# A change to a kernel

A Trainium2 kernel in Tile. Each change is traced through the code before it is run; then its result is given, and at the end why.

## The inputs

From the reference program:

~~~python
D_MODEL = 1024
BATCH = 1
SEQ = 2048
DEPTH = 1
CHUNK = 64
N_LEFT_CHUNKS = 8
A_HEADS = 8
A_HEAD_DIM = 64
A_WIDTH = A_HEADS * A_HEAD_DIM
REL_CLIP = 128
R_HEADS = 8
R_KEY_DIM = 64
R_VAL_DIM = 128
R_QK_WIDTH = R_HEADS * R_KEY_DIM
R_V_WIDTH = R_HEADS * R_VAL_DIM
ROPE_BASE = 10000.0
NORM_EPS = 1e-6
GN_EPS = 1e-5
NEG_INF = -1e30
IN_SPLITS = (A_WIDTH, A_WIDTH, A_WIDTH, A_WIDTH, R_QK_WIDTH, R_QK_WIDTH, R_V_WIDTH, R_V_WIDTH, D_MODEL, D_MODEL)
IN_WIDTH = 4 * A_WIDTH + 2 * R_QK_WIDTH + 2 * R_V_WIDTH + 2 * D_MODEL
kernel_name = "hybrid_chunk_attn_retention_gated"
_drawn_inputs = setup_inputs
def setup_inputs(seed: int = 0) -> dict:
    key = jax.random.key(seed)
    ks = jax.random.split(key, 10)
    x = jax.random.normal(ks[0], (BATCH, SEQ, D_MODEL), jnp.float32)
    norm_gain = 1.0 + 0.01 * jax.random.normal(ks[1], (DEPTH, D_MODEL), jnp.float32)
    w_in = jax.random.normal(ks[2], (DEPTH, D_MODEL, IN_WIDTH), jnp.float32) * D_MODEL ** -0.5
    rel_bias = 0.5 * jax.random.normal(ks[3], (DEPTH, A_HEADS, 2 * REL_CLIP + 1), jnp.float32)
    gn_gain = 1.0 + 0.01 * jax.random.normal(ks[4], (DEPTH, R_V_WIDTH), jnp.float32)
    w_out_attn = jax.random.normal(ks[5], (DEPTH, A_WIDTH, D_MODEL), jnp.float32) * A_WIDTH ** -0.5
    w_out_ret = jax.random.normal(ks[6], (DEPTH, R_V_WIDTH, D_MODEL), jnp.float32) * R_V_WIDTH ** -0.5
    w_out = jax.random.normal(ks[7], (DEPTH, D_MODEL, D_MODEL), jnp.float32) * D_MODEL ** -0.5
    final_gain = 1.0 + 0.01 * jax.random.normal(ks[8], (D_MODEL,), jnp.float32)
    return {"x": x, "norm_gain": norm_gain, "w_in": w_in, "rel_bias": rel_bias,
            "gn_gain": gn_gain, "w_out_attn": w_out_attn, "w_out_ret": w_out_ret,
            "w_out": w_out, "final_gain": final_gain}
def setup_inputs(seed=0):
    import zlib
    import numpy as np
    out = dict(_drawn_inputs(seed))
    spreads = {}
    factors = {'norm_gain': 7.951, 'rel_bias': 5.108, 'gn_gain': 8.0, 'final_gain': 5.996}
    for name, (base, spread) in spreads.items():
        noise = np.random.default_rng([zlib.crc32(name.encode()), seed]).standard_normal(out[name].shape)
        drawn = base * np.exp(spread * noise) if base else spread * noise
        out[name] = __import__('jax').numpy.asarray(drawn.astype(out[name].dtype))
    for name, factor in factors.items():
        out[name] = (out[name] * factor).astype(out[name].dtype)
    return out
~~~

## The kernel

This version passes the check below. Parts that the changes do not touch are left out, as marked.

~~~python
from collections import deque
from contextlib import ExitStack
import numpy as np
import concourse.bass as bass
import concourse.tile as tile
from concourse import mybir
from concourse._compat import with_exitstack
from concourse.masks import make_identity
F32 = mybir.dt.float32
F32R = mybir.dt.float32r
BF16 = mybir.dt.bfloat16
I32 = mybir.dt.int32
# ... lines 13 to 17 left out
P = 128
SEQ = 2048
DM = 1024
CHUNK = 64
HEADS = 8
HD = 64
DV = 128
B = 512
NB = SEQ // B
T = 256
WIN = 640
ROPE_BASE = 10000.0
NORM_EPS = 1e-6
GN_EPS = 1e-5
MASK = 1e30
RSQRT_MAGIC = 1597463007.0
C_QA, C_KA, C_VA, C_GA = 0, 512, 1024, 1536
C_QR, C_KR, C_VR, C_GR = 2048, 2560, 3072, 4096
C_MA, C_MR = 5120, 6144
ORDERS = {"p": (0, 4, 1, 2, 3, 5, 6), "g": (0, 1, 3, 2, 4, 5, 6)}
ORDERS["h"] = (0, 5, 1, 2, 4, 3, 6)
ORDERS["f"] = LAST = (0, 3, 1, 2, 4, 5, 6)
ORDERS["s"], ORDERS["o"], ORDERS["l"] = (0, 4, 3, 1, 2, 5, 6), (0, 4, 1, 2, 3, 5, 6), (0, 4, 1, 2, 5, 6, 3)
AHEAD = 3
PARTS = 8
RAWS = 3
# ... lines 44 to 50 stand in the diff
PR_BUFS = 4
ATT_FILLS = (1.0, 1.0)
PV_LAG = 3
RET_FILLS = (1.9, 2.2)
# ... lines 55 to 60 stand in the diff
ONE = 31
@with_exitstack
def hybrid_kernel(
    ctx: ExitStack,
    tc: tile.TileContext,
    x: bass.AP,
    norm_gain: bass.AP,
    w_in: bass.AP,
    rel_rev: bass.AP,
    gn_gain: bass.AP,
    w_out_attn: bass.AP,
    w_out_ret: bass.AP,
    w_out: bass.AP,
    final_gain: bass.AP,
    rot_k: bass.AP,
    rot_q: bass.AP,
    dmask: bass.AP,
    kdecay: bass.AP,
    onehot: bass.AP,
    out: bass.AP,
):
    nc = tc.nc
    gammas = [1.0 - 2.0 ** (-5.0 - h) for h in range(HEADS)]
    const = ctx.enter_context(tc.tile_pool(name="const", bufs=1))
    res = ctx.enter_context(tc.tile_pool(name="res", bufs=1))
    wp = ctx.enter_context(tc.tile_pool(name="wp", bufs=1))
    small = ctx.enter_context(tc.tile_pool(name="small", bufs=4))
    ps_acc = ctx.enter_context(tc.tile_pool(name="ps_acc", bufs=4, space=PSUM))
    dram = ctx.enter_context(tc.tile_pool(name="dram", bufs=1, space=DRAM))
    phase = [None]
    epool, xpool = [None], [None]
# ... lines 92 to 95 left out
    def C(name, dt=F32):
        return wp.tile([P, 512], dt, tag="c", bufs=CS, name=name)
    def E(name, dt=F32, shape=(P, 512)):
        return epool[0].tile(list(shape), dt, tag="e", name=name)
    def TR(name):
        return xpool[0].tile([P, 512], F32, tag="tr", name=name)
    def D(name, shape, dt=F32):
        return dram.tile(list(shape), dt, name=name)
    def open_phase(name, e_bufs, tr_bufs=0):
        st = ExitStack()
        phase[0] = st
        epool[0] = st.enter_context(tc.tile_pool(name=f"e_{name}", bufs=e_bufs, reuse_waits="tile"))
        if tr_bufs:
            xpool[0] = st.enter_context(
                tc.tile_pool(name=f"tr_{name}", bufs=tr_bufs, space=PSUM, reuse_waits="tile")
# ... lines 111 to 157 left out
    def rsqrt(v, y, tmp, hv):
# ... lines 159 to 163 left out
        if v.shape[-1] == 1:
# ... lines 165 to 168 left out
        for _ in range(3):
# ... lines 170 to 172 left out
    def split(dst_h, dst_l, src, eng=None):
        act.copy(dst_h, src)
        (eng or dve).tensor_tensor(dst_l, src, r32(dst_h), ALU.subtract)
    PRODUCTS = [(0, "b11", "x"), (4, "t2", "y"), (5, "t3", "v"), (1, "b21", "x"),
                (3, "t1", "z"), (2, "t4", "w"), (6, "b22", "z")]
# ... lines 178 to 187 left out
    def later(n, fn):
        order[0] += 1
        deferred.append((steps[0] + n, order[0], fn, free[0]))
        deferred.sort(key=lambda e: e[:2])
    def emit(at=0):
        _, _, fn, was = deferred.pop(at)
# ... lines 194 to 196 left out
    def put(lag, dst, src):
        later(lag, lambda: dma(dst, src))
    def soon(n, fn):
        later(n, fn) if ahead[0] else fn()
    def flush():
        while at := [n for n, e in enumerate(deferred) if not e[3]]:
            emit(at[0])
    class Chunk:
        def __init__(self, job, c):
            self.job, self.c = job, c
            self.raw, self.parts, self.b = None, {}, None
            self.ps, self.started, self.done, self.got = {}, set(), set(), {}
        def load(self, js=None):
            self.raw = self.raw or []
            for j in range(self.job.kh) if js is None else js:
                raw = wp.tile([P, 4, T], F32, tag="raw", bufs=RAWS, name=f"raw_{self.job.name}_{self.c}_{j}")
                (dma if self.job.resident else act.dma_start)(raw, self.job.stream(self.c, j))
                self.raw.append(raw)
        def half(self, j, c):
            if self.job.paired[self.c]:
                return self.raw[j].rearrange("p k (i h c) -> p k h i c", i=4, h=2)[:, :, c]
            return self.raw[j][:, :, c * P:(c + 1) * P]
        def shaped(self, t):
            return t.rearrange("p k (i c) -> p k i c", i=4) if self.job.paired[self.c] else t
        def make(self, key, src, eng):
            name = f"{self.job.name}_{self.c}_{key}"
            ws = [wp.tile([P, 4, P], F32R, tag="p", bufs=PARTS, name=f"w{i}_{name}") for i in "hl"]
            wh, wl = (self.shaped(w) for w in ws)
            act.copy(wh, src)
            soon(LO_LAG if strict[0] else 0, lambda: eng.tensor_tensor(wl, src, r32(wh), ALU.subtract))
# ... lines 227 to 242 left out
    SUMS_OF = (("t1", "b12", "b11"), ("t2", "b22", "t1"), ("t3", "b12", "b22"), ("t4", "b21", "t2"))
    SUM_AT = {
        "p": {0: ("t1", "t2"), 4: ("t3",), 3: ("t4",)},
        "g": {0: ("t1", "t2"), 2: ("t3",), 6: ("t4",)},
        "f": {0: ("t1", "t2"), 2: ("t3",), 6: ("t4",)},
        "first": {0: ("t1",), 3: ("t2",), 2: ("t3",), 5: ("t4",)},
        "second": {1: ("t1", "t2"), 2: ("t3",), 5: ("t4",)},
        "s": {0: ("t1",), 3: ("t2",), 1: ("t3",), 2: ("t4",)},
        "o": {0: ("t1", "t2"), 4: ("t3",), 3: ("t4",)},
        "l": {0: ("t1", "t2"), 4: ("t3",), 2: ("t4",)},
        "h": {0: ("t1", "t2", "t3"), 5: ("t4",)},
        "loose": {0: ("t1", "t2", "t3"), 3: ("t4",)},
    }
    class Strassen(Chunk):
# ... lines 257 to 259 left out
        def sum(self, dst, one, two, ring=None):
            b = self.b
            if dst in b:
                return
            name = f"{dst}_{self.job.name}_{self.c}"
            t = wp.tile([P, 4, P], F32, tag="t", bufs=SUMS, name=name) if ring is None else \
                ring(name).rearrange("p (k c) -> p k c", k=4)
            b[dst] = self.shaped(t)
            pool.tensor_tensor(b[dst], b[one], b[two], ALU.subtract)
        def before(self):
# ... lines 270 to 272 left out
            for k, q in enumerate(((1, 1), (1, 0), (0, 1), (0, 0)) if last else ((0, 0), (1, 1), (1, 0), (0, 1))):
                later(1 + 3 * k, lambda q=q: load(q))
        def sums(self, n):
            if self.b is None and len(self.raw or ()) == 2:
                self.b = {f"b{j + 1}{c + 1}": self.half(j, c) for j in range(2) for c in range(2)}
            for s in SUMS_OF:
                if s[0] in SUM_AT[self.job.orders[self.c] if strict[0] else "loose"].get(n, ()):
                    early = (self.c >= self.job.front or self.c == 0 and s[0] != "t4") and (
                        self.job.orders[self.c] != "h" or s[0] != "t3")
                    self.sum(*s, None if early else E)
        def prepare(self, n):
            self.sums(n)
            for s in SUMS_OF:
                if s[0] == PRODUCTS[n][1]:
                    self.sum(*s)
            late = pool if n in self.job.lo_pool else dve
            self.make(n, self.b[PRODUCTS[n][1]], late)
# ... lines 290 to 297 left out
        def gather(self, n):
# ... lines 299 to 305 left out
            elif n == 1:
                dve.tensor_tensor(self.u2, ps["y"], self.u2, ALU.add)
            elif n == 2:
                self.u3 = C(f"u3_{name}")
                dve.tensor_tensor(self.u3, ps["v"], self.u2, ALU.add)
            elif n == 3:
                self.epilogue(0, 0, ps["x"], True)
            elif n == 6:
                dve.tensor_tensor(self.u2, ps["z"], self.u2, ALU.add)
                self.epilogue(0, 1, self.u2, False)
            if n in (2, 4) and {2, 4} <= done:
                c22 = C(f"c22_{name}")
                dve.tensor_tensor(c22, ps["z"], self.u3, ALU.add)
                self.epilogue(1, 1, c22, False)
            if n in (2, 4, 5) and {2, 4, 5} <= done:
                dve.tensor_tensor(self.u3, ps["w"], self.u3, ALU.add)
                self.epilogue(1, 0, self.u3, False)
    class Side(Strassen):
        def __init__(self, job, c, a):
            super().__init__(job, c)
            self.a, self.tag = a, f"_{a}"
        def bank(self, name):
            if name not in self.ps:
                self.ps[name] = ACC(f"ps_{self.job.name}_{self.c}_{name}_{self.a}")
            return self.ps[name]
        def epilogue(self, i, j, src, ps):
            self.job.epilogue(self.c, i, j, src, ps, self.a)
    class Rows(Strassen):
        def __init__(self, job, c):
            super().__init__(job, c)
            self.sides = [Side(job, c, a) for a in range(2)]
# ... lines 337 to 386 stand in the diff
            wh, wl = (
                wp.tile([P, 4, P], F32R, tag="p", bufs=PARTS, name=f"w{i}_{name}")
                .rearrange("p k c -> p (k c)").rearrange("p (k c) -> p k c", k=2)
                for i in "hl"
            )
# ... lines 392 to 397 stand in the diff
            wh, wl = self.parts.pop(at)
            for side in self.sides:
                o = side.bank(bank)
                first = bank not in side.started and kk == 0
                for k in range(2):
                    for t in range(2):
                        tok = slice((2 * side.a + t) * P, (2 * side.a + t + 1) * P)
                        rh, rl = (R[m][i][:, 2 * kk + k, tok] for i in range(2))
                        for q, (r, w) in enumerate(((rh, wh), (rh, wl), (rl, wh))):
                            pe.matmul(
                                o[:, t * T:(t + 1) * T], r, w[:, k, :],
                                start=first and k + t + q == 0, stop=kk == 1 and k + t + q == 4,
                                skip_group_check=True,
                            )
                    if k == 0:
                        yield True
                if kk:
                    side.started.add(bank)
                    side.gather(n)
                if side.a == 0:
                    yield True
    class Plain(Chunk):
# ... lines 420 to 422 left out
        def prepare(self, n):
            c, i, j = self.at(n)
            if i == 0:
                self.make((c, j), self.half(j, c), dve)
# ... lines 427 to 437 left out
    class Front(Chunk):
        def prepare(self, n):
# ... lines 440 to 446 left out
            dve.tensor_tensor(ws[1], src, r32(ws[0]), ALU.subtract)
# ... lines 448 to 454 left out
    class Job:
        def __init__(self, name, n, stream, epilogue, lo_pool=(), kh=2, resident=None, before=None, front=0, rows=()):
# ... lines 457 to 459 left out
            self.when = 0 if not resident else 2 * (kh - 1)
            self.lead = 1 if not resident else kh
            kind = lambda c: Plain if resident else Front if name == "p0" and c < front else \
                Rows if c in rows else Strassen
            self.chunks = [kind(c)(self, c) for c in range(n)]
            per = range(4 * kh) if resident else ORDERS[name[0]]
# ... lines 466 to 476 left out
            seq = [(c, k) for c in range(front, n) for k in (
                per if resident else ORDERS[self.orders[c]] if c not in rows else
                [(m, kk) for m in ORDERS["g"] for kk in range(2)])]
# ... lines 480 to 482 left out
                ]
                if name == "p1":
                    seq[1], seq[2] = seq[2], seq[1]
            self.seq = [(self.chunks[c], n) for c, n in seq]
            self.size = 4 * len(self.seq)
    ready = [0]
    seq = []
    def prime(n):
        while ready[0] < min(n, len(seq)):
            _, ch, k = seq[ready[0]]
            ch.prepare(k)
            ready[0] += 1
            if ahead[0] and strict[0] and ready[0] + 1 < len(seq):
                _, ch, k = seq[ready[0] + 1]
                if isinstance(ch, Strassen):
                    ch.sums(k)
    def dense(jobs):
        chunks = [ch for job in jobs for ch in job.chunks]
        following = dict(zip(chunks, chunks[1:]))
        starts = [k for k, (job, ch, n) in enumerate(seq) if isinstance(ch, Plain) and ch.at(n)[2] == 0]
        count, begins = {}, {}
# ... lines 504 to 510 stand in the diff
                sooner.pop(begins[ch] - lead)
        two_.raw, three.raw = [], []
        at = begins[one]
        sooner[at - 9], sooner[at - 6] = (one, [0]), (one, [1])
        first_out = jobs[-1].chunks[0]
        at = begins[first_out]
        for lead in RAW_LEADS:
            sooner.pop(at - lead)
        sooner[at - 8], sooner[at - 5] = (first_out, [0]), (first_out, [1])
        operands = {begins[ch] - 2: ch for ch in begins if ch.job.before}
        for at, (job, ch, n) in enumerate(seq):
            free[0] = job.name[0] == "g"
            count[ch] = count.get(ch, 0) + 1
            if at in sooner:
                ch2, js = sooner[at]
                if ch2.raw is None or js[0]:
                    len(ch2.raw or ()) == js[0] and ch2.load(js)
            if count[ch] == job.when + 1 and ch in following and following[ch].raw is None:
                following[ch].load()
            prime(at + ahead[0] + 1)
            while starts and starts[0] <= at + job.lead:
                _, ch2, n2 = seq[starts.pop(0)]
                ch2.before(n2)
            if at in operands:
                operands[at].before()
            for _ in ch.product(n):
                yield True
                free[0] = job.name[0] == "g"
            for fn in hooks.get((job.name, ch.c, n), ()):
                fn()
            yield True
    def step():
        steps[0] += 1
        while deferred and deferred[0][0] <= steps[0]:
            emit()
        going = next(stream[0], None) is not None
        free[0] = False
        while deferred and not going:
            emit()
        return going
    def fill(n):
        credit[0] += n
# ... lines 553 to 555 left out
    def run_to(n):
        while steps[0] < n and step():
            pass
# ... lines 559 to 566 left out
    def start_up():
        nc.scalar.dma_start(ng, norm_gain.rearrange("o (k p) -> p (o k)", p=P))
        act.mul(ng, ng, DM ** 0.5)
        ch = jobs[0].chunks[:2]
        xa, xb = ([[E(f"x{i}_{t}_{f}") for f in range(2)] for t in range(4)] for i in "ab")
        junks = [C(f"junk_{k}") for k in range(2)]
        raws = [wp.tile([P, 4, T], F32, tag="raw", bufs=RAWS, name=f"raw_f{n}") for n in range(3)]
        for c in jobs[0].chunks[:3]:
            c.raw = []
        left, right = slice(0, P), slice(P, T)
        ch[0].b = {"b11": raws[0][:, :, left], "b12": raws[0][:, :, right],
                   "b21": raws[1][:, :, left], "b22": raws[1][:, :, right]}
        ch[1].b = {"b11": raws[2][:, :, left], "b12": raws[2][:, :, right]}
# ... lines 580 to 582 left out
        def quarter(c, key):
            j, h = int(key[1]) - 1, int(key[2]) - 1
            dma(ch[c].b[key], w_cols(w_in, jobs[0].cols[c], 2, j)[:, :, h * P:(h + 1) * P])
        ss = {i: small.tile([P, 4, 2], F32, tag="ss", bufs=2, name=f"ss_{i}") for i in "ab"}
        nn = {i: [small.tile([P, 4], F32, tag=f"n{v}", bufs=2, name=f"n{v}_{i}") for v in range(4)] for i in "ab"}
        def squares(xs, i, t, on_dve=False):
            for f in range(2):
                junk = junks[on_dve].bitcast(BF16)[:, 512 * f:512 * f + 512]
                if on_dve:
                    dve.tensor_tensor_reduce(
                        junk, xs[t][f], xs[t][f], 1.0, 0.0, ALU.mult, ALU.add, ss[i][:, t, f:f + 1]
                    )
                else:
                    act.activation(junk, xs[t][f], AF.Square, accum_out=ss[i][:, t, f:f + 1])
        def chain(i, t0, t1):
            deviation(ss[i][:, t0:t1], *(n[:, t0:t1] for n in nn[i]))
        def scale(xs, i, t, f, on_act=False):
            r = nn[i][0][:, t:t + 1]
            if on_act:
                act.mul(xs[t][f], xs[t][f], r)
            else:
                dve.tensor_scalar(xs[t][f], xs[t][f], r, None, ALU.mult)
        def turn(ps, k, xs, f, ts=range(4)):
            for t in ts:
                pe.transpose(ps[:, t * P:(t + 1) * P], xs[t][f][:, k * P:(k + 1) * P], ident)
        def hi(m, k, ps, g):
            act.activation(R[m][0][:, k, :], ps, AF.Copy, scale=ng[:, g:g + 1])
        def lo(m, k, ps, g):
            dve.scalar_tensor_tensor(
                R[m][1][:, k, :], ps, ng[:, g:g + 1], r32(R[m][0][:, k, :]), ALU.mult, ALU.subtract
            )
        for i in range(2):
            ch[1].b[f"b2{i + 1}"] = E(f"b2{i + 1}", shape=(P, 4, P))
        for t in range(4):
            rows(xa, 0, t)
        for c in range(2):
            quarter(c, "b11")
            quarter(c, "b12")
        rows(xb, B, 0)
        rows(xb, B, 1)
        for c in range(2):
            quarter(c, "b21")
            quarter(c, "b22")
            rows(xb, B, 2 + c)
        ps = [TR(f"pa0_{k}") for k in range(4)]
        for t0 in (0, 2):
            for t in (t0, t0 + 1):
                squares(xa, "a", t)
            if t0:
                prime(1)
            chain("a", t0, t0 + 2)
            for t in (t0, t0 + 1):
                scale(xa, "a", t, 0, t == 3)
            for k in range(4):
                turn(ps[k], k, xa, 0, (t0, t0 + 1))
            if not t0:
                for t in (0, 1):
# ... lines 640 to 649 left out
        a11 = [E(f"a11_{k}") for k in range(4)]
        for k in range(4):
            act.activation(a11[k], ps[k], AF.Copy, scale=ng[:, k:k + 1])
# ... lines 653 to 659 left out
        chain("b", 0, 4)
        for k in range(4):
            hi(1, k, ps[k], 4 + k)
            lo(1, k, ps[k], 4 + k)
        prime(6)
        a12 = [E(f"a12_{k}") for k in range(4)]
        run_to(16)
        for f in (0, 1):
            for t in range(4):
                scale(xb, "b", t, f, t % 2)
        prime(8)
        for k in range(4):
            act.activation(a12[k], ps[k], AF.Copy, scale=ng[:, 4 + k:5 + k])
        run_to(24)
        ps = [TR(f"p21_{k}") for k in range(4)]
        for k in range(4):
            turn(ps[k], k, xb, 0)
        for k in range(4):
            hi(6, k, ps[k], k)
            lo(6, k, ps[k], k)
            if k == 1:
                run_to(28)
        run_to(32)
        a21 = [E(f"a21_{k}") for k in range(4)]
        s3 = [E(f"s3_{k}") for k in range(4)]
        for k in range(4):
            act.activation(a21[k], ps[k], AF.Copy, scale=ng[:, k:k + 1])
            dve.scalar_tensor_tensor(s3[k], ps[k], ng[:, k:k + 1], a11[k], ALU.mult, ALU.subtract)
        run_to(36)
        ps = [TR(f"p22_{k}") for k in range(4)]
        for k in range(4):
            turn(ps[k], k, xb, 1)
        for k in range(4):
            hi(2, k, ps[k], 4 + k)
            lo(2, k, ps[k], 4 + k)
        run_to(48)
        s2, s1, s4 = a11, a21, a12
        for k in range(4):
            dve.scalar_tensor_tensor(s2[k], ps[k], ng[:, 4 + k:5 + k], s3[k], ALU.mult, ALU.add)
            pool.tensor_tensor(s4[k], a12[k], s2[k], ALU.subtract)
        for k in range(4):
            dve.scalar_tensor_tensor(s1[k], ps[k], ng[:, 4 + k:5 + k], a21[k], ALU.mult, ALU.add)
            to_parts(4, k, s2[k])
        run_to(52)
        prime(17)
        for k in range(4):
            to_parts(5, k, s3[k])
        run_to(56)
        prime(18)
        for k in range(2):
            to_parts(6, k, s4[k])
        run_to(60)
        for k in range(2, 4):
            to_parts(6, k, s4[k])
        run_to(64)
        prime(19)
        for k in range(4):
            to_parts(3, k, s1[k])
    def second_half(at):
        ss = small.tile([P, 8, 2], F32, tag="ss8", bufs=1, name="ss8")
        rs = small.tile([P, 8], F32, tag="rs8", bufs=1, name="rs8")
# ... lines 721 to 728 left out
        def chain():
            tiny = TR("tiny")
            y = tiny[:, 0:8]
            tmp, v = (small.tile([P, 8], F32, tag=f"{n}8", bufs=1, name=f"{n}8") for n in "tv")
# ... lines 733 to 736 left out
        def piece(k):
            tiles = {}
            def fetch(i, f):
                a = tiles[i, f] = E(f"xs_{k}_{i}_{f}", shape=(P, 4, P))
# ... lines 741 to 757 left out
            def first():
                s1 = tiles["s1"] = E(f"s1_{k}")
                pool.tensor_tensor(s1, tiles[1, 0], tiles[1, 1], ALU.add)
                store(2, tiles[1, 1], 2)
                store(3, s1, 4)
            def second():
                a11 = tiles[0, 0]
                s2 = tiles["s2"] = E(f"s2_{k}")
                dve.tensor_tensor(s2, tiles["s1"], a11, ALU.subtract)
                dve.tensor_tensor(tiles[1, 0], tiles[1, 0], a11, ALU.subtract)
                store(0, a11, 2)
                store(4, s2, 4)
                store(5, tiles[1, 0], 4)
            def third():
                a12 = tiles[0, 1]
                s4 = E(f"s4_{k}")
                pool.tensor_tensor(s4, a12, tiles["s2"], ALU.subtract)
                store(1, a12, 2)
                store(6, s4, 4)
# ... lines 777 to 785 left out
    def refill(m, k, src, lag, low=None):
# ... lines 787 to 789 left out
        later(lag + 2, lambda: (low or dve).tensor_tensor(wl, r32(wl), r32(wh), ALU.subtract))
    def reload(n):
        m, at = PRODUCTS[n][0], LAST.index(n)
# ... lines 793 to 795 left out
    def w_cols(w, col, n, j):
        rows = w.shape[1] // n
        return w[0, rows * j:rows * j + rows, col:col + T].rearrange("(k p) f -> p k f", p=P)
    def w_stream(w, cols, n=2):
        def stream(c, j):
            return w_cols(w, cols[c], n, j)
# ... lines 802 to 804 left out
    def two(name, shape=(P, 512)):
        return [E(f"{n}_{name}", F32R, shape) for n in "hl"]
    def ep_qa(cc, b, j, src, ps):
        p = 2 * cc + j
        def go():
            qh, ql = two(f"qa_{b}_{p}")
            act.mul(qh, src, -0.125)
            def rest():
                dve.scalar_tensor_tensor(ql, src, -0.125, r32(qh), ALU.mult, ALU.subtract)
# ... lines 814 to 817 left out
    def ep_ka(cc, b, j, src, ps):
        p = 2 * cc + j
        def go():
            kh, kl = two(f"ka_{b}_{p}")
            act.copy(kh, src)
            def rest():
                dve.tensor_tensor(kl, src, r32(kh), ALU.subtract)
# ... lines 825 to 835 left out
    def ep_va(cc, b, j, src, ps, a):
        parts = src.rearrange("p (t q u d) -> p q u t d", t=2, q=2, u=2)
        vt = []
        def high(q):
            vt.append(E(f"vat_{b}_{a}_{j}_{q}", F32R, (P, 2, 2, P)))
            act.copy(vt[q][:, :, :, 0:HD], parts[:, q])
        def low(q):
            dve.tensor_tensor(vt[q][:, :, :, HD:P], parts[:, q], r32(vt[q][:, :, :, 0:HD]), ALU.subtract)
            for u in range(2):
                dst = vascr[4 * j + 2 * q + u][b][:, T * a:T * a + T]
                put(PUT, r32(dst), r32(vt[q][:, u]).rearrange("p t c -> p (t c)"))
# ... lines 847 to 853 left out
        for t, src in zip(tables[kind, cc, b], two_):
            dma(t, src[:, b * B:(b + 1) * B])
    firsts = {}
    def ep_rotated(kind):
        def epilogue(cc, b, j, src, ps):
# ... lines 859 to 866 left out
            ts = [E(f"t{n}_{nm}") for n in range(2)]
            def cross(n):
                dve.tensor_tensor(ts[n], xs[1 - n], s, ALU.mult)
            def own(n):
                dve.tensor_tensor(xs[n], xs[n], c, ALU.mult)
            def both(n):
                dve.tensor_tensor(xs[n], xs[n], ts[n], ALU.add if n else ALU.subtract)
            late = 0 if b % 2 else ROT_LATE
            for n in range(2):
                later(late + 1 + n, lambda n=n: cross(n))
                later(late + 3 + 2 * n, lambda n=n: own(n))
                later(late + 4 + 2 * n, lambda n=n: both(n))
            (keys if kind == "k" else queries)(cc, b, xs, nm, late)
        return epilogue
    def parted(xs, nm, at, eng, dst):
        ws = {}
        def high(n):
            ws[n] = two(f"{nm}_{n}")
            act.copy(ws[n][0], xs[n])
        def low(n):
            eng.tensor_tensor(ws[n][1], xs[n], r32(ws[n][0]), ALU.subtract)
            for i in range(2):
                put(PUT, dst(i, n), halves(ws[n][i]))
# ... lines 890 to 892 left out
    def queries(cc, b, xs, nm, late):
        parted(xs, nm, late + 9, dve, lambda i, h: r32(qrscr[cc][b][:, :, :, h, i]).rearrange("u i c t -> (i c) u t"))
    def keys(cc, b, xs, nm, late):
        parted(xs, nm, late + 9, pool, lambda i, h: r32(krscr[cc][b][:, i, :, :, h]).rearrange("u i c t -> (i c) u t"))
        def turn(u):
# ... lines 898 to 904 left out
            def high(n):
                kt.append(E(f"kdt_{nm}_{u}_{n}", F32R, (P, 2, 2, P)))
                act.copy(kt[n][:, :, :, 0:HD], pk[:, 2 * n:2 * n + 2])
            def low(n):
                dve.tensor_tensor(
                    kt[n][:, :, :, HD:P], pk[:, 2 * n:2 * n + 2], r32(kt[n][:, :, :, 0:HD]), ALU.subtract
# ... lines 911 to 915 left out
        for u in range(2):
            later(late + 15 + 4 * u, lambda u=u: turn(u))
    def ep_vr(cc, b, j, src, ps, a):
# ... lines 919 to 922 left out
        def centred():
            sm = small.tile([P, 4], F32, tag="vsum", name=f"vsum_{nm}")
            vv.append(E(f"vrt_{nm}", shape=(P, 4, DV)))
# ... lines 926 to 929 left out
        def high():
            vv.extend(two(f"vr_{nm}", (P, 4, DV)))
            act.copy(vv[1], vv[0])
        def low():
            pool.tensor_tensor(vv[2], vv[0], r32(vv[1]), ALU.subtract)
# ... lines 935 to 940 left out
    def ep_gate(dst, silu):
        def epilogue(cc, b, j, src, ps):
# ... lines 943 to 952 left out
            put(8, dst[2 * cc + j][b], g)
        return epilogue
    def projection(name, s, kinds, lo_pool=(), front=0):
        rows = [c for c, (col, _, _) in enumerate(kinds) if col in (C_VA, C_VR)]
        cols = [col + (2 * T if c in rows else T) * cc for c, (col, _, cc) in enumerate(kinds)]
        def epilogue(c, i, j, src, ps, *a):
            kinds[c][1](kinds[c][2], 2 * s + i, j, src, ps, *a)
        for c, (col, _, cc) in enumerate(kinds):
# ... lines 961 to 964 left out
        job = Job(name, len(kinds), w_stream(w_in, cols), epilogue, lo_pool, front=front, rows=rows)
        job.cols = cols
        job.paired = [col in (C_KR, C_QR) for col, _, _ in kinds]
# ... lines 968 to 981 left out
    def finish_yr(h, b, m, lead, hold=0):
# ... lines 983 to 988 left out
        later(lead, gated)
        later(lead + 2, lambda: pool.tensor_tensor(a, a, r, ALU.mult))
        if m is None:
            put(lead + 8, yrscr[h], a)
            return
        wh, wl = (w[:, h % 4, :] for w in R[m])
        at = max(lead + 5, hold - steps[0])
        later(at, lambda: act.copy(wh, a))
        later(at + 2, lambda: dve.tensor_tensor(wl, a, r32(wh), ALU.subtract))
# ... lines 998 to 1028 left out
    def fill_wo(k):
# ... lines 1030 to 1034 left out
        s2, s3, s4 = (E(f"ws{n}_{k}") for n in (2, 3, 4))
        wo[4, k], wo[5, k], wo[2, k], wo[6, k] = s2, s3, a[1, 1], s4
        def place(m, t, eng):
            later(1, lambda: act.copy(R[m][0][:, k, :], t))
            later(3, lambda: eng.tensor_tensor(R[m][1][:, k, :], t, r32(R[m][0][:, k, :]), ALU.subtract))
        def sums():
            dve.tensor_tensor(s3, a[1, 0], a[0, 0], ALU.subtract)
            place(0, a[0, 0], pool)
            dve.tensor_tensor(s2, s3, a[1, 1], ALU.add)
        def rest():
            pool.tensor_tensor(s4, a[0, 1], s2, ALU.subtract)
# ... lines 1046 to 1048 left out
        later(10, sums)
        later(13, rest)
    def place_wo(m, first, every):
        for k in range(4):
            def low(k=k):
                eng = pool if k == 2 else dve
                eng.tensor_tensor(R[m][1][:, k, :], wo[m, k], r32(R[m][0][:, k, :]), ALU.subtract)
# ... lines 1056 to 1069 left out
    def ep_out(c, i, j, src, ps):
        t = 2 * c + j
        xr, fg = jobs[-1].chunks[c].got.pop((i, j))
        if c not in rows_out:
            rows_out[c] = ({}, small.tile([P, 2, 2], F32, tag="fs", bufs=3, name=f"fs_{c}"))
        tiles, fs = rows_out[c]
# ... lines 1076 to 1085 left out
        def finish():
            if not tiny:
                tiny.append(TR("tiny"))
            y = tiny[0][:, 0:2]
            r, tmp, v = (small.tile([P, 2], F32, tag=f"f{n}", bufs=2, name=f"f{n}_{c}") for n in "rtv")
# ... lines 1091 to 1098 left out
            def scaled(j, f):
# ... lines 1100 to 1104 left out
                dst = out[0, (2 * c + j) * P:(2 * c + j + 1) * P, 512 * f:512 * f + 512]
                if last and not f:
                    act.dma_start(dst, a)
                else:
                    put(4, dst, a)
# ... lines 1110 to 1116 left out
    def attention(s, sbp, ps_wide):
# ... lines 1118 to 1128 left out
        def load_q(h, b, un):
            q = E(f"qa_{h}_{b}_{un}", F32R, (P, 2, T))
            rows = qascr[h // 2][b][64 * (h % 2):64 * (h % 2) + 64, un]
            for half in range(2):
                dma(r32(q[64 * half:64 * half + 64]), r32(rows))
# ... lines 1134 to 1137 left out
        def load_bias(h):
            row = escr[h]
            bt = sbp.tile([P, WIN], F32, tag="bt", bufs=2, name=f"bt_{h}")
# ... lines 1141 to 1155 left out
        def soft(h, b, un, a):
# ... lines 1157 to 1175 left out
            pr = sbp.tile([P, WIN], F32, tag="pr", bufs=PR_BUFS, name=f"pr_{nm}")
# ... lines 1177 to 1192 left out
        def weighted(h, b, un, pr2):
# ... lines 1194 to 1197 left out
            for gr in range(nk // 2):
                js = [2 * gr + 1, 2 * gr] if gr in (0, nk // 2 - 1) else [2 * gr, 2 * gr + 1]
                tp = ACC(f"tp_{h}_{b}_{un}_{gr}")
                ok, none, parts = [], [], []
                for n, j in enumerate(js):
                    for a in range(2):
                        c = (2 * n + a) * P
                        if lo[a] <= j < hi[a]:
# ... lines 1206 to 1208 left out
                            ok.append(c)
                        else:
                            none.append(c)
                c0, c1 = ok[0], ok[-1] + P
                assert c1 - c0 == len(ok) * P
                def part(which, gr=gr, tp=tp, none=none, parts=parts, c0=c0, c1=c1):
                    t = E(f"pt{which}_{h}_{b}_{un}_{gr}", F32R)
                    parts.append(t)
# ... lines 1217 to 1220 left out
                    else:
                        dve.tensor_tensor(t[:, c0:c1], tp[:, c0:c1], r32(parts[0][:, c0:c1]), ALU.subtract)
                def product(gr=gr, js=js, parts=parts):
                    for n, j in enumerate(js):
                        k = 2 * un + j if b > 0 else j + 4
                        v4 = vts[h, b - 1 + k // 4][:, k % 4, :]
                        for i, t in enumerate(parts):
# ... lines 1228 to 1254 left out
        for m in range(len(units) + 1):
            if m < len(units):
                h, b, un = units[m]
                if m + 1 < len(units):
                    h2, b2, un2 = units[m + 1]
                    load_q(h2, b2, un2)
                    if un2 == 0:
                        if s and b2 == 2:
                            load_k(h2, 1)
                        load_k(h2, b2)
# ... lines 1265 to 1276 left out
                prs[m].append(soft(h, b, un, 1))
# ... lines 1278 to 1282 left out
    def retention(s, ps_ret):
        RET_FILL = RET_FILLS[s]
        ssq = ps_ret.tile([32, 512], F32, tag="ssq", bufs=1, name="ssq")
        state = epool[0].tile([HD, 2, DV], F32, tag="state", bufs=1, name="state")
        sstks = {}
        todo = [(p, st) for p in range(4) for st in range(4 * s, 4 * s + 4)]
        tiles, values, dms = {}, {}, {}
        begun = [False]
        def load_scored(p, st):
# ... lines 1292 to 1301 left out
            for i in range(2):
                q = E(f"qr_{nm}_{i}", F32R, (P, 2, T))
                for half in range(2):
                    dma(
                        r32(q[64 * half:64 * half + 64]),
                        r32(qrscr[cc][b][un, 2 * (p % 2) + i]).rearrange("c h n t -> (c h) n t"),
                    )
                qs.append(q)
            tiles[p, st] = ks, qs
        def load_valued(p, st):
# ... lines 1312 to 1316 left out
            for t in range(2):
                v = E(f"vr_{nm}_{t}", F32R, (P, 2, 2, DV))
                dma(r32(v), r32(vrscr[p][b][:, 2 * un + t]))
                vs.append(v)
            values[p, st] = vs, kd.rearrange("p i (t c) -> p i t c", t=2)
        def load_state(p, st):
            if st == 4:
                dma(state.rearrange("p i c -> p (i c)"), stscr[p])
                sstk = epool[0].tile([P, 2, DV], F32R, tag="sstk", bufs=2, name=f"sstk_{p}_{st}")
                dma(r32(sstk).rearrange("p i c -> p (i c)"), r32(skscr[p]))
                sstks[p, 4] = sstk
        def load_mask(p, i):
            dms.setdefault(p, []).append(E(f"dm_{p}_{i}")[:, 0:T + P])
            dma(dms[p][i], dmask[2 * p + i])
        def scores(p, st, i):
            nm = f"{p}_{st}_{i}"
            ks, qs = tiles[p, st]
            sp = ps_ret.tile([P, 512], F32, tag="sr", bufs=2, name=f"sr_{nm}")[:, 0:T + P]
            for kk in range(2):
                o = sp[:, kk * T:T + kk * P]
                kcol = ks[:, i, kk * P:(kk + 1) * P]
                pe.matmul(o, kcol, qs[i][:, 0, kk * P:], start=True, stop=False)
                pe.matmul(o, kcol, qs[i][:, 1, kk * P:], start=False, stop=True)
# ... lines 1340 to 1344 left out
            def high(sm):
                got.append(E(f"sh_{nm}", F32R)[:, 0:T + P])
                act.copy(got[0], sm)
                later(2, lambda: low(sm))
            def low(sm):
                got.append(E(f"sl_{nm}", F32R)[:, 0:T + P])
                pool.tensor_tensor(got[1], sm, r32(got[0]), ALU.subtract)
            later(1, masked)
            return got
        def update(p, st):
            vs, kd = values[p, st]
            kv = ACC(f"kv_{p}_{st}")
            for i in range(2):
                for kk in range(2):
                    pe.matmul(
                        kv[:, i * 256:(i + 1) * 256], kd[:, i, kk, :], vs[kk][:, :, i, :],
                        start=(kk == 0), stop=(kk == 1),
                    )
            kvv = kv.rearrange("p (i c) -> p i c", i=2)
            def added():
                if st == 0:
                    dve.tensor_copy(state, kvv[0:64, :, 0:DV])
                for i in range(2 if st else 0):
                    dve.scalar_tensor_tensor(
                        state[:, i, :], state[:, i, :], float(gammas[2 * p + i] ** T), kvv[0:64, i, 0:DV],
                        ALU.mult, ALU.add,
                    )
                dve.tensor_tensor(state, kvv[0:64, :, DV:2 * DV], state, ALU.add)
                dve.tensor_tensor(state, kvv[64:128, :, 0:DV], state, ALU.add)
                dve.tensor_tensor(state, kvv[64:128, :, DV:2 * DV], state, ALU.add)
                sstk = epool[0].tile([P, 2, DV], F32R, tag="sstk", bufs=2, name=f"sstk_{p}_{st}")
                sstks[p, st + 1] = sstk
                if st == 3:
                    put(2, stscr[p], state.rearrange("p i c -> p (i c)"))
                later(3, lambda: high(sstk))
            def high(sstk):
                act.copy(sstk[0:64], state)
                later(1, lambda: low(sstk))
            def low(sstk):
                dve.tensor_tensor(sstk[64:128], state, r32(sstk[0:64]), ALU.subtract)
                if st == 3:
                    put(3, r32(skscr[p]), r32(sstk).rearrange("p i c -> p (i c)"))
            later(1, added)
# ... lines 1388 to 1390 left out
        def output(p, st, i, parts, ops):
# ... lines 1392 to 1399 left out
            for kk in range(2):
                vh, vl = (vs[kk][:, n, i, :] for n in range(2))
                c = slice(kk * T, T + kk * P)
                ok = o[:, kk * P:]
                for n, (v, t) in enumerate(((vh, sh), (vh, sl), (vl, sh))):
                    pe.matmul(ok, v, t[:, c], start=(st == 0 and kk == 0 and n == 0), stop=(n == 2),
                              skip_group_check=bool(kk))
        def evacuate(p, st, ops):
# ... lines 1408 to 1421 left out
            def high(o2):
                got.append(E(f"o2h_{nm}", F32R))
                act.copy(got[0], o2)
                later(2, lambda: low(o2))
            def low(o2):
                got.append(E(f"o2l_{nm}", F32R))
                pool.tensor_tensor(got[1], o2, r32(got[0]), ALU.subtract)
            later(1, out_)
            def sums():
                sure(lambda: len(got) == 2)
                for i in range(2):
                    r = 8 * b + 2 * p + i
                    for n, t in enumerate(got):
                        pe.matmul(
                            ssq[:, un * T:(un + 1) * T], ohr[:, ONE - r:ONE - r + 32],
                            t[:, i * T:(i + 1) * T],
                            start=not begun[0], stop=(p == 3 and st == 4 * s + 3 and i == 1 and n == 1),
                            skip_group_check=True,
                        )
                        begun[0] = True
            return sums
# ... lines 1443 to 1449 left out
        items = [(p, st, i) for p, st in todo for i in range(2)]
        fill(13)
        parts = {items[0]: scores(*items[0])}
        fill(RET_FILL)
        parts[items[1]] = scores(*items[1])
        fill(RET_FILL * 2)
        for n, (p, st, i) in enumerate(items):
            m = n // 2
            if i == 0:
                ops = ps_ret.tile([P, 512], F32, tag="o", bufs=1, name=f"o_{p}_{st}")
                if st < 7:
                    update(p, st)
# ... lines 1462 to 1470 left out
            if n + 2 < len(items):
                parts[items[n + 2]] = scores(*items[n + 2])
# ... lines 1473 to 1485 left out
        for _ in range(3):
# ... lines 1487 to 1491 left out
        chain.append(lambda: dma(rsscr[s], y))
        for n, fn in enumerate(chain):
            later(1 + n, fn)
        fill(len(chain))
    st = open_phase("proj0", E_PROJ, 4)
# ... lines 1497 to 1504 left out
    for s in range(2):
        jobs.append(Job(f"ba{s}", 4, w_stream(w_out_attn, [T * c for c in range(4)], 1), ep_ba(s),
                        kh=1, resident=RYA[s], before=before_ba(s)))
    for s in range(2):
        jobs.append(Job(f"br{s}", 4, w_stream(w_out_ret, [T * c for c in range(4)]), ep_br(s),
                        resident=RYR[s], before=before_br(s)))
    jobs.append(Job("out", 8, mx_stream, ep_out, (2, 5), before=before_out))
    end, at = {}, 0
# ... lines 1513 to 1515 left out
    def hook(name, c, n, fn):
        hooks.setdefault((name, c, n), []).append(fn)
# ... lines 1518 to 1531 left out
    seq.extend((job, ch, n) for job in jobs for ch, n in job.seq)
    for j in (jobs[0], jobs[2]):
        for i in range(2):
            hook(j.name, i, 1 if j is jobs[2] else (0, 1, 1), lambda j=j, i=i: j.chunks[2].load([i]))
    start_up()
    ahead[0] = AHEAD
    def tables_():
        oh = E("oh", shape=(P, NOH))
        ext = E("ext", shape=(HEADS, 257))
        row = E("row", shape=(HEADS, 511))
# ... lines 1542 to 1553 left out
    def heads(s):
        st = open_phase(f"att{s}", E_ATT)
        with tc.tile_pool(name=f"sbp{s}", bufs=1, reuse_waits="tile") as sbp:
            with tc.tile_pool(name=f"ps_wide{s}", bufs=1, space=PSUM, reuse_waits="tile") as ps_wide:
# ... lines 1558 to 1561 left out
        with tc.tile_pool(name=f"ps_ret{s}", bufs=1, space=PSUM, reuse_waits="tile") as ps_ret:
# ... lines 1563 to 1573 left out
    st = open_phase("proj1", E_PROJ, 4)
    ch = jobs[2].chunks[1]
    ch.b = {}
    for key in ("b11", "b12", "b21", "b22"):
        ch.b[key] = E(f"{key}_p1", shape=(P, 4, P))
        j, h = int(key[1]) - 1, int(key[2]) - 1
        dma(ch.b[key], w_cols(w_in, jobs[2].cols[1], 2, j)[:, :, h * P:(h + 1) * P])
# ... lines 1581 to 1592 left out
    for s, (first, every, of) in enumerate((YR_0, YR_1)):
        for n, (i, h) in enumerate((i, h) for i in range(1 - s, 2) for h in range(HEADS)):
# ... lines 1595 to 1599 left out
    while step():
        pass
    st.close()
def _constants():
    half = HD // 2
    inv = np.power(np.float32(ROPE_BASE), -np.arange(half, dtype=np.float32) / np.float32(half))
# ... lines 1606 to 1612 left out
    gq, gk = (np.repeat(g.reshape(2, 4, 1, SEQ), half, axis=2).reshape(2, P, SEQ) for g in (gq, gk))
# ... lines 1614 to 1628 left out
_INS = ["x", "norm_gain", "w_in", "rel_rev", "gn_gain", "w_out_attn", "w_out_ret", "w_out",
        "final_gain", "rot_k", "rot_q", "dmask", "kdecay", "onehot"]
def kernel(**inputs):
    import concourse.bacc as bacc
    from concourse.bass_utils import run_bass_kernel_spmd
    given = {k: np.asarray(v) for k, v in inputs.items()}
    given["rel_rev"] = given.pop("rel_bias")[0, :, ::-1]
    given.update(_constants())
    nc = bacc.Bacc("TRN2", target_bir_lowering=False, num_devices=1)
    arrays, args = {}, []
    for name in _INS:
        a = np.ascontiguousarray(given[name])
        arrays[f"in_{name}_dram"] = a
        args.append(
            nc.dram_tensor(f"in_{name}_dram", a.shape, mybir.dt.from_np(a.dtype), kind="ExternalInput").ap()
        )
    args.append(nc.dram_tensor("out_0_dram", (1, SEQ, DM), F32, kind="ExternalOutput").ap())
# ... lines 1646 to 1649 left out
~~~

## The check

Each version is built for the chip and then run in the instruction-level simulator with its race detector on. The run must end, and the outputs must be finite and agree with the reference within bounds. A version can fail by a data race, a semaphore race, a deadlock, NaN or inf, wrong values, a read of memory that it has not written, or a refusal by the build. The simulator fills memory that was never written with NaN and refuses most reads of bytes that still belong to an earlier tile. Tile gives a tile its slot at its first write; tiles of one tag take their slots in the order in which the code first writes them, while other ready work may be reordered; a deadlock over slots is found when the kernel is built. The race detector takes semaphore waits and drains, with what follows from them, as order. Queue order serves between TensorE's matmuls and transposes, except in the row-tile case below; on another engine it does not order a compute instruction's write after an earlier compute instruction's read, whatever the distance. It also counts as data races, when nothing orders them, two engines on one PSUM bank and 32-partition quadrant, reads included; two matmuls from different row tiles of one tiling mode into one bank and quadrant; and two Pool instructions in which different Q7 cores both read or both write the same 16 partitions, the cores being counted from each operand's start partition. A wait on an engine's compute instruction covers its earlier compute instructions. Most reads of SBUF or PSUM bytes last written under another tensor's name are refused, padding included.

## Change 1, to the kernel above

~~~diff
--- before.py
+++ after.py
@@ -44,7 +44,7 @@
 SUMS = 3
 LO_LAG = 4
 CS = 6
-E_PROJ = 23
+E_PROJ = 19
 E_ATT = 16
 E_RET = 22
 E_MRG = 23
@@ -55,6 +55,7 @@
 ROT_LATE = 10
 PUT = 6
 RAW_LEADS = (9, 8)
+ROW_LEADS = (8, 7, 6, 5)
 TR_LATER = 16
 YR_0 = (2, 10, 1)
 YR_1 = (102, 15, 2)
@@ -337,50 +338,30 @@
             self.b = {}
         def load(self, js=None):
             self.raw = self.raw or []
-            for j in range(2) if js is None else js:
-                for h in range(2):
-                    src = w_cols(w_in, self.job.cols[self.c] + T * h, 2, j)
-                    name = f"raw_{self.job.name}_{self.c}_{j}{h}"
-                    if j == 0:
-                        raw = wp.tile([P, 4, T], F32, tag="raw", bufs=RAWS, name=name)
-                        act.dma_start(raw, src)
-                        bs = [raw[:, 2 * kk:2 * kk + 2] for kk in range(2)]
-                    else:
-                        bs = [E(f"{name}_{kk}", shape=(P, 2, T)) for kk in range(2)]
-                        for kk in range(2):
-                            act.dma_start(bs[kk], src[:, 2 * kk:2 * kk + 2])
-                    self.b[f"b{j + 1}{h + 1}"] = bs
-                self.raw.append(j)
-        def made(self, dst, one, two, into=None):
-            if dst in self.b:
-                return
-            name = f"{dst}_{self.job.name}_{self.c}"
-            if into:
-                ts = self.b[into]
-            elif dst == "t1":
-                ts = [
-                    wp.tile([P, 4, P], F32, tag="t", bufs=SUMS, name=f"{name}_{kk}")
-                    .rearrange("p k c -> p (k c)").rearrange("p (k c) -> p k c", k=2)
-                    for kk in range(2)
-                ]
+            for j in range(4) if js is None else js:
+                k, h = ((0, 0), (0, 1), (1, 1), (1, 0))[j]
+                name = f"raw_{self.job.name}_{self.c}_{k}{h}"
+                if k:
+                    raw = epool[0].tile([P, 4, T], F32, tag="late", bufs=2, name=name)
+                else:
+                    raw = wp.tile([P, 4, T], F32, tag="raw", bufs=RAWS, name=name)
+                act.dma_start(raw, w_cols(w_in, self.job.cols[self.c] + T * h, 2, k))
+                self.b[f"b{k + 1}{h + 1}"] = [raw[:, 2 * kk:2 * kk + 2] for kk in range(2)]
+                self.raw.append(raw)
+        SUMS_AFTER = {1: ("t1", "t2", 0), 2: ("t1", "t2", 1), 3: ("t3", 0), 4: ("t3", 1), 6: ("t4", 0), 7: ("t4", 1)}
+        def made(self, dst, kk):
+            one, two = {s[0]: s[1:] for s in SUMS_OF}[dst]
+            into = {"t1": "b11", "t3": "b12", "t4": "b21"}
+            if dst == "t2":
+                t = wp.tile([P, 4, P], F32, tag="t", bufs=SUMS, name=f"t2_{self.job.name}_{self.c}_{kk}")
+                t = t.rearrange("p k c -> p (k c)").rearrange("p (k c) -> p k c", k=2)
             else:
-                ts = [E(f"{name}_{kk}", shape=(P, 2, T)) for kk in range(2)]
-            for kk in range(2):
-                pool.tensor_tensor(ts[kk], self.b[one][kk], self.b[two][kk], ALU.subtract)
-            self.b[dst] = ts
+                t = self.b[into[dst]][kk]
+            pool.tensor_tensor(t, self.b[one][kk], self.b[two][kk], ALU.subtract)
+            self.b.setdefault(dst, []).append(t)
         def sums(self, at):
-            n, kk = at
-            if kk:
-                return
-            if n == 0:
-                self.made("t1", "b12", "b11")
-                self.made("t2", "b22", "t1")
-            elif n == 3:
-                self.made("t3", "b12", "b22", "b12")
-            elif n == 4:
-                self.made("t4", "b21", "t2", "b21")
+            pass
         def prepare(self, at):
-            self.sums(at)
             n, kk = at
             src = self.b[PRODUCTS[n][1]][kk]
             name = f"{self.job.name}_{self.c}_{n}_{kk}"
@@ -392,6 +373,9 @@
             act.copy(wh, src)
             soon(LO_LAG, lambda: dve.tensor_tensor(wl, src, r32(wh), ALU.subtract))
             self.parts[at] = wh, wl
+            *dsts, half = self.SUMS_AFTER.get(2 * ORDERS["g"].index(n) + kk, (0,))
+            for dst in dsts:
+                self.made(dst, half)
         def product(self, at):
             n, kk = at
             m, _, bank = PRODUCTS[n]
@@ -504,7 +488,8 @@
         for at, (job, ch, n) in enumerate(seq):
             if isinstance(ch, Strassen):
                 begins.setdefault(ch, at)
-        sooner = {at - lead: (ch, [j]) for ch, at in begins.items() for j, lead in enumerate(RAW_LEADS)}
+        sooner = {at - lead: (ch, [j]) for ch, at in begins.items()
+                  for j, lead in enumerate(ROW_LEADS if isinstance(ch, Rows) else RAW_LEADS)}
         one, two_, three = jobs[2].chunks[:3]
         for ch in (one, two_, three):
             for lead in RAW_LEADS:
~~~

### Trace

1. The hunks in order.
   - Hunk 1: `E_PROJ` goes 23 -> 19, so tag `e` of the phase pools `proj0` and `proj1` has 19 slots.
   - Hunk 2: adds `ROW_LEADS = (8, 7, 6, 5)`.
   - Hunk 3: `Rows.load` now makes four loads of `[P, 4, T]`, two under tag `raw` and two under a new tag `late` (bufs=2, in `epool[0]`). `made` works half by half: t1 goes into b11, t3 into b12, t4 into b21, and t2 uses tag `t`. `sums` becomes empty.
   - Hunk 4: `prepare` ends by making the sums listed in `SUMS_AFTER`.
   - Hunk 5: `sooner` uses four leads for a Rows chunk.

2. Space. One `late` tile is 4*256*4 = 4096 bytes per partition, and two take 8192. The `e` slot is set by its largest tile: (P, 512) F32, (P, 4, P) and (P, 2, T) are all 2048 bytes. Four slots fewer give back 8192. The printed shapes balance exactly.

3. In-place sums. Is b11 overwritten before its low part is read? `ORDERS["g"]` is (0, 1, 3, 2, 4, 5, 6).
   - The positions are 0,1: b11; 2,3: t2; 4,5: b21; 6,7: t3; 8,9: t1; 10,11: t4; 12,13: b22.
   - Position 0, prepared at step s, defers `dve.tensor_tensor(wl, src, r32(wh), ...)` to s+4.
   - A Rows item yields once per side at k == 0, once after side 0, and once at the end of the item, which is four steps. Position 1 is thus prepared at s+4.
   - `step()` runs `while deferred and deferred[0][0] <= steps[0]: emit()` before it advances the stream. The low read of b11[0] is traced before `made("t1", 0)` writes it.
   - The second half follows the same way, with the low read before position 2.
   Tile tracks the write after the read across engines. This closes for b11.

4. The other sums.
   - After position 1, t2[0] = b22[0] - t1[0]. Position 2 reads it.
   - After position 3, t3[0] overwrites b12[0], which t1[0] has already read. The first use is position 6.
   - The last trips are positions 6 and 7, which write t4 over b21[0] and b21[1]. Their low reads were due before positions 5 and 6, and t4 is used at 10 and 11.
   - b22 is never overwritten and serves 12 and 13.
   - `*dsts, half` on the default `(0,)` gives no sums. `made` finds `one, two` in `SUMS_OF`, and the lists grow in order 0, 1.
   - The t2 tile is `[P, 4, P]` viewed as `[P, 2, 256]`, equal to `raw[:, 2*kk:2*kk+2]`. All operands are SBUF tensors from partition 0, legal on Pool.

5. Loads. The leads 8, 7, 6, 5 call `load([0])` to `load([3])`. The guard `len(ch2.raw or ()) == js[0]` sees 0, 1, 2, 3, because each load appends once. The first prepare of a chunk comes at `begins - 3` with `ahead` 3, so all four precede it. If no raw exists when the preceding chunk starts, `following[ch].load()` issues all four. Behind a 7-item Strassen chunk starting at b, the keys are b-1, b, b+1 and b+2; the following chunk's keys lie past them.

6. The pops `sooner.pop(begins[ch] - lead)` still use (9, 8) for `jobs[2].chunks[:3]`. Would a Rows chunk there lose its key 9? Chunk 1 has quarter tiles, so it is Strassen, and the hook key `1` for chunks 0 and 1 is a plain integer, so both are Strassen. The kind of chunk 2 depends on lines left out (the `kinds` lists). No finding rests on it.

7. Now the smaller `e` ring outside Rows. Who else needs 23? `open_phase("proj0", E_PROJ, 4)` precedes `start_up()`, so start-up runs with 19 `e` slots and 4 `tr` slots.
   - `xa` and `xb` are 4*2 tiles each, 16 in all. `b21`, `b22` of chunk 1 add 2, giving 18.
   - `a11` adds 4. The four `xa` tiles with f = 0 can go once the `pa0` transposes are done, and those need no further `e` slot. With one slot free and four released, this step closes.

8. Next comes `a12`, 4 tiles. They are copied from the PSUM tiles `ps` of the second half of `xa`. By then all 8 `xa` tiles can be free: 8 (xb) + 2 + 4 (a11) + 4 (a12) = 18. This fits in 19.

9. Then the `p21` part. `turn(ps[k], k, xb, 0)` reads the f = 0 tiles of `xb`, so those 4 can go. The loop is:
   `act.activation(a21[k], ps[k], ...)`
   `dve.scalar_tensor_tensor(s3[k], ps[k], ng[:, k:k + 1], a11[k], ...)`
   - k = 0 first-writes `a21_0` and `s3_0`; k = 1 and 2 add two each; k = 3 writes `a21_3` and `s3_3`. That is 8 new `e` tiles.
   Which earlier ones are still held?
   - `a11`: 4, since `s2, s1, s4 = a11, a21, a12` rewrites them in place later from `p22`.
   - `a12`: 4, since `pool.tensor_tensor(s4[k], a12[k], s2[k], ...)` comes later.
   - `xb` with f = 1: 4, since `turn(ps[k], k, xb, 1)` into `p22_k` reads them later.
   - `a21` and `s3` are themselves read after `p22`, by `s1`, `s2` and `to_parts(5, ...)`.
   The total is 4 + 4 + 4 + 8 = 20, without counting chunk 1's `b21` and `b22`.

10. Can an `xb` f = 1 tile be released early enough to supply slot 20? Each of those four tiles is read by the transposes of every k, column block k*P. The last is k = 3, into `p22_3`. Tag `tr` has 4 slots, all held by `p21_0` to `p21_3`, so the four `p22` tiles need all four `p21` tiles released. The release of `p21_3` needs its readers, among them the writes of `a21_3` and `s3_3`. `s3_3` is the twentieth tile of step 9. It waits for an `e` slot from `a11`, `a12`, `a21`, `s3` or `xb` f = 1, and each of those is released only after work on `p22`:
    - `xb` f = 1 after the `p22_3` transposes;
    - `a11[k]` after `s2[k]`, which reads `p22_k` and needs `xb` f = 1 of every t. `a11[k]` stays as `s2[k]` until `pool.tensor_tensor(s4[k], a12[k], s2[k], ...)` and `to_parts(4, k, s2[k])`.

11. That last item may need a correction: reordering might run some k fully and free an `a11[0]`. `p22_0` can take the slot of `p21_0`, and, if nothing in the lines left out holds them back, `s2[0]`, `s4[0]` can then run. Then `to_parts(4, 0, s2[0])` would free `a11_0`. Its body is left out, but by its name and arguments it fills the resident operand `R[4]`, and its call stands after `run_to(48)` with nothing in the printed lines that forbids early work. So the bare count of 20 has a possible escape, depending on unseen lines.
    Chunk 1's `b21` and `b22` add pressure. Start-up runs 64 steps of front items, 16 at four each. `prime(8)` covers the first eight; the rest are prepared up to `prime(17)` at step 52, which is traced after the `p22` part. If the second eight read `b21`, `b22` again, 22 slots are wanted at the end of step 9. That sits just under the old 23 and is three over the new 19. Front's preparation is partly left out.
    With 22 wanted, the wait already falls on the fifth to sixth tile of the eight: 14 held plus 5 makes 19, so `s3_2` waits. An escape would need three tiles retired through `p22` work that the code places after all eight.

12. The `late` tag itself: Rows after Rows waits for the earlier b21, b22, whose last readers do not need the new ones. No cycle shows there. Rows also gives up its own `e` tiles, but no Rows chunk helps during start-up.

13. Weighing. The in-place sums and the loads close. The fault met first is the ring of 19 in start-up: at least 20 tiles are wanted at `s3_3` while `p22`, whose transposes would free the `xb` tiles, waits for the `p21` banks read by those same writes. The forecast is a slot cycle that is found when the kernel is built. A scheduler escape through early retirement, or the left-out kind of chunk 2 in `p1`, are the lesser alternatives.

Verdict before the run: it deadlocks (chance of passing: 22 in 100).

### Result

The version deadlocked.

~~~text
DeadlockException: Deadlock detected!
Tile p22_3_837 (needed by I-850, InstMatmult from kernel.py::120) is waiting for a slot of tag 'tr' of pool 'tr_proj0' (bufs=4); all of that tag's slots are held by p21_3_738, p22_0_834, p22_1_835, p22_2_836.
Tile s3_3_808 (needed by I-816, InstTensorScalarPtr from kernel.py::120) is waiting for a slot of tag 'e' of pool 'e_proj0' (bufs=19); all of that tag's slots are held by a11_0_582, a11_1_583, a11_2_584, a11_3_585, a12_0_655, a12_1_656, a12_2_657, a12_3_658, a21_0_801, a21_1_802, a21_2_803, a21_3_804, s3_0_805, s3_1_806, s3_2_807, xb_0_1_445, xb_1_1_447, xb_2_1_449, xb_3_1_451.
If the tiles on a line above must be live at the same time, raise bufs= for their tag or give some of them another tag.
  line 1631, in kernel: with tile.TileContext(nc) as tc:
~~~

## Trying a fix

Steps 9 and 10 found it. `s3_3` lacks a twentieth `e` slot; its 19 holders are `a11`, `a12`, `a21`, three `s3`, four `xb`. `p22_3` waits for `p21_3` in `tr`. The two `late` slots are idle then, so they can hold `s3` without more space.

~~~diff
--- before.py
+++ after.py
@@ -667,5 +667,9 @@
         run_to(32)
         a21 = [E(f"a21_{k}") for k in range(4)]
-        s3 = [E(f"s3_{k}") for k in range(4)]
+        s3 = [
+            t.rearrange("p k c -> p (k c)")[:, 512 * i:512 * i + 512]
+            for t in [epool[0].tile([P, 4, T], F32, tag="late", bufs=2, name=f"s3_{n}") for n in range(2)]
+            for i in range(2)
+        ]
         for k in range(4):
             act.activation(a21[k], ps[k], AF.Copy, scale=ng[:, k:k + 1])
~~~

The named holders fall from 19 to 16 at `s3_3`, so `p21_3` can retire. After `xb`, `a11`, `a12` and `a21` leave 7 of 19 `e` slots, the same 7 as 23 less 16 before the change. `late` already exists, so no space is added. A `Rows` load must wait for `to_parts(5, ...)`, which needs no such load. The likelier risk is a later phase short of `e` slots, hidden so far; passing is favoured. Chance of passing: 66 in 100.

The patched version deadlocked.

~~~text
DeadlockException: Deadlock detected!
Tile raw_p0_4_1_1231 (needed by I-1232, InstDMACopy from kernel.py::120) is waiting for a slot of tag 'raw' of pool 'wp' (bufs=3); all of that tag's slots are held by raw_p0_3_00_1005, raw_p0_3_01_1039, raw_p0_4_0_1229.
If the tiles on a line above must be live at the same time, raise bufs= for their tag or give some of them another tag.
  line 1635, in kernel: with tile.TileContext(nc) as tc:
~~~

### A second try, on top of the first

The first fault is gone; one it hid shows. At chunk 3's first item, `following[ch].load()` traces both chunk 4 loads; `raw_p0_4_1` finds `raw` held by `raw_p0_3_00`, `raw_p0_3_01` and `raw_p0_4_0`. Only positions 0 to 2 are then prepared. In-place t3 keeps `raw_p0_3_01` until position 7, t1 keeps `raw_p0_3_00` until 9. Their `act.copy` calls stand behind the waiting `act.dma_start` on ScalarE, which likely bars them. The `into` lines set this off. A repair must trace the load after those copies: the `sooner` leads 9 and 8 place it after positions 7 and 8. A `Rows` behind a `Rows` would repeat the slip in `late`: lead 6 precedes position 11, lead 5 position 13. Leads 5 and 3 follow them.

~~~diff
--- before.py
+++ after.py
@@ -56,5 +56,5 @@
 PUT = 6
 RAW_LEADS = (9, 8)
-ROW_LEADS = (8, 7, 6, 5)
+ROW_LEADS = (8, 7, 5, 3)
 TR_LATER = 16
 YR_0 = (2, 10, 1)
@@ -511,5 +511,6 @@
                 if ch2.raw is None or js[0]:
                     len(ch2.raw or ()) == js[0] and ch2.load(js)
-            if count[ch] == job.when + 1 and ch in following and following[ch].raw is None:
+            if (count[ch] == job.when + 1 and ch in following and following[ch].raw is None
+                    and not isinstance(ch, Rows)):
                 following[ch].load()
             prime(at + ahead[0] + 1)
~~~

Behind a 14-item `Rows` chunk beginning at B, the next Strassen loads fall at B+5 and B+6, with positions up to 7 and 8 prepared. One takes the third `raw` slot, the other that of `raw_p0_3_01`. The `late` loads still precede their uses: b22 at lead 5 before t2, b21 at lead 3 before position 4. No space is added. A shortage of `e` slots in a later phase may still be hidden; passing is slightly favoured. Chance of passing: 60 in 100.

The patched version passed the check.

The build and the simulated run passed; the patched version was not run on a chip. The two tries together cure both cycles; the second gives up the early load behind a `Rows` chunk. The first rests on `to_parts`, whose body is left out; the pass bears it out. Whether `ROW_LEADS` needed its change is unproven: that hunk ran only beside the other, and whether one `Rows` follows another rests on left-out `kinds`. "The `into` lines set this off" is too wide: t3 already overwrote b12; putting t1 into b11 was new. "A repair must trace the load after those copies" is too strict: the patch traces the second load before the copy of position 9, because the slot that `raw_p0_3_01` gives up after position 7 is enough.

## Why change 1 failed

The rule, from the messages and Tile's slot behaviour: a first write waits for a slot, and a cycle of such waits is refused at build. With 23 `e` slots the start-up lines had room for the 20 tiles, so the `p21` evacuation could finish and `tr` could turn over.

The second fault follows the same rule over `raw`: a load may be traced ahead of its slot's last readers only if they can still run while it waits. Before the change t1 had its own tiles of tag `t`. The b11 tile was then needed only by t1 and by positions 0 and 1, whose copies were traced before the early load of the following chunk. Reusing b11 for t1 lengthened its life past that load and took this protection away. That the waiting load holds back later copies on its engine is likely: the second result agrees with it, and tracing the load later passed.

On a chip. The build stops while the instructions are being ordered, so no program exists and nothing reaches a chip.

The trace in hindsight. The forecast was right about the first result. Steps 9 and 10 decided it.

Step 11 is false in "`s3_2` waits". The message has `s3_2` holding a slot and `s3_3` waiting, and `b21` and `b22` are not among the 19 holders, so the demand was 20, not 22. That count rested on `Front` preparation that is partly left out. The escape in step 11, which would free an `a11` tile early, rested on lines left out, among them the `to_parts` body. The result settles it: `p22_0` to `p22_2` had slots, yet all four `a11` tiles were still held.

Step 13 is false in "The in-place sums and the loads close." Step 5 followed the loads of a `Rows` chunk, but of the chunk behind it only the keys, not `following[ch].load()` at the first `Rows` item, which the first try's run then showed deadlocked. Step 6 left the kind of `p1`'s chunk 2 open. `sooner.pop` is called without a default and a `Rows` chunk sets no key at lead 9, so the pass speaks for `Strassen`; part of the lines that build `seq` is left out. Step 12's "No cycle shows there" did not weigh the order of the loads and copies on ScalarE either; whether that mattered in `late` rests on the left-out `kinds`.

To carry over. When a change lowers `bufs` of a shared tag, count the live tiles at every phase that uses the tag, start-up included. Then check whether the work that would free a slot needs a slot of another tag, here one in PSUM, whose holder is released only after the waiting write. When a change writes sums in place, recount how long each tile lives, and check every later first write under that tag that is traced before the tile's last readers: those readers must be able to run while it waits, or another slot must be free for it.
